# A change to a kernel

A Trainium2 kernel in Tile. Each change is traced through the code before it is run; then its result is given, and at the end why.

## The inputs

From the reference program:

~~~python
D_MODEL = 1024
BATCH = 1
SEQ = 1024
DEPTH = 2
N_HEADS = 16
N_KV_HEADS = 2
HEAD_DIM = 64
GROUP = N_HEADS // N_KV_HEADS
ROT_DIM = HEAD_DIM // 4
ROPE_THETA = 500000.0
WINDOW = 128
BLOCK = 128
CONV_CH = D_MODEL // 2
CONV_WIDTH = 31
D_FF = -(-(8 * D_MODEL) // (3 * 256)) * 256
EPS = 1e-6
Q_W = N_HEADS * HEAD_DIM
KV_W = N_KV_HEADS * HEAD_DIM
IN_W = Q_W + 2 * KV_W + 2 * CONV_CH + 2 * D_MODEL
SPLITS = tuple(int(s) for s in np.cumsum([Q_W, KV_W, KV_W, CONV_CH, CONV_CH, D_MODEL])[:])
kernel_name = "hybrid_swa_sink_conformer_gated"
_drawn_inputs = setup_inputs
def setup_inputs(seed: int = 0) -> dict:
    key = jax.random.key(seed)
    ks = jax.random.split(key, 16)
    f32 = jnp.float32
    def nrm(k, shape, scale):
        return jax.random.normal(k, shape, f32) * scale
    return {
        "x": nrm(ks[0], (BATCH, SEQ, D_MODEL), 1.0),
        "norm_mix": 1.0 + nrm(ks[1], (DEPTH, D_MODEL), 0.02),
        "w_in": nrm(ks[2], (DEPTH, D_MODEL, IN_W), D_MODEL ** -0.5),
        "q_norm": 1.0 + nrm(ks[3], (DEPTH, HEAD_DIM), 0.02),
        "k_norm": 1.0 + nrm(ks[4], (DEPTH, HEAD_DIM), 0.02),
        "sinks": nrm(ks[5], (DEPTH, N_HEADS), 0.5),
        "conv_w": nrm(ks[6], (DEPTH, CONV_WIDTH, CONV_CH), CONV_WIDTH ** -0.5),
        "conv_b": nrm(ks[7], (DEPTH, CONV_CH), 0.02),
        "conv_ln_g": 1.0 + nrm(ks[8], (DEPTH, CONV_CH), 0.02),
        "conv_ln_b": nrm(ks[9], (DEPTH, CONV_CH), 0.02),
        "w_conv_out": nrm(ks[10], (DEPTH, CONV_CH, D_MODEL), CONV_CH ** -0.5),
        "w_out": nrm(ks[11], (DEPTH, D_MODEL, D_MODEL), D_MODEL ** -0.5),
        "norm_ffn": 1.0 + nrm(ks[12], (DEPTH, D_MODEL), 0.02),
        "w_gate_up": nrm(ks[13], (DEPTH, D_MODEL, 2 * D_FF), D_MODEL ** -0.5),
        "w_down": nrm(ks[14], (DEPTH, D_FF, D_MODEL), D_FF ** -0.5),
    }
def setup_inputs(seed=0):
    import zlib
    import numpy as np
    out = dict(_drawn_inputs(seed))
    spreads = {}
    factors = {'norm_mix': 4.544,
     'q_norm': 8.0,
     'k_norm': 8.0,
     'sinks': 28.707,
     'conv_b': 3.132,
     'conv_ln_g': 5.149,
     'conv_ln_b': 5.727,
     'norm_ffn': 2.893}
    for name, (base, spread) in spreads.items():
        noise = np.random.default_rng([zlib.crc32(name.encode()), seed]).standard_normal(out[name].shape)
        drawn = base * np.exp(spread * noise) if base else spread * noise
        out[name] = __import__('jax').numpy.asarray(drawn.astype(out[name].dtype))
    for name, factor in factors.items():
        out[name] = (out[name] * factor).astype(out[name].dtype)
    return out
~~~

## The kernel

This version passes the check below. Parts that the changes do not touch are left out, as marked.

~~~python
import heapq
import itertools
from contextlib import ExitStack
import numpy as np
import concourse.bass as bass
import concourse.tile as tile
from concourse import mybir
from concourse.masks import make_identity
from concourse._compat import with_exitstack
F32 = mybir.dt.float32
F32R = mybir.dt.float32r
U32 = mybir.dt.uint32
AF = mybir.ActivationFunctionType
ALU = mybir.AluOpType
AX = mybir.AxisListType
PSUM = bass.MemoryType.PSUM
DRAM = bass.MemoryType.DRAM
P = 128
T = 1024
D = 1024
DEPTH = 2
KD = D // P
NB = T // P
HD = 64
NH = 16
CC = 4
CW = 31
DFF = 2816
NF = DFF // P
EPS = 1e-6
NEG = -1.0e30
HALF = 512
V_GM = 0
V_GF = 8
V_GQ = 16
V_GK = 17
V_CB = 18
V_LG = 22
V_LB = 26
V_CWT = 30
V_SK = V_CWT + CC * CW
NV = V_SK + NH
W_Q, W_K, W_V, W_U, W_UG, W_GA, W_GB = 0, 8, 9, 10, 14, 18, 26
@with_exitstack
def trunk(ctx, tc, xT, win, wcv, wout, wgu, wdn, vecs, cosT, sinT, outT):
    nc = tc.nc
    def pool(name, bufs=1, space=None, stack=None):
        kw = dict(name=name, bufs=bufs, reuse_waits="tile")
        if space is not None:
            kw["space"] = space
        if space is DRAM:
            kw.pop("reuse_waits")
        return (stack or ctx).enter_context(tc.tile_pool(**kw))
    cst = pool("cst")
    hlp = pool("hl")
    wp = pool("w")
    tp = pool("t")
    sm = pool("sm", 2)
    dp = pool("dp", 1, DRAM)
    psm = pool("psm", 1, PSUM)
    order = ctx.enter_context(tc.manual_schedule(engines=MAN))
    ident = cst.tile([P, P], F32, name="ident")
    make_identity(nc, ident)
    onesD = cst.tile([P, 1], F32, name="onesD")
    nc.gpsimd.memset(onesD, 1.0 / D)
    onesC = cst.tile([P, 1], F32, name="onesC")
    nc.gpsimd.memset(onesC, 1.0 / HALF)
    onesmat = cst.tile([P, P], F32, name="onesmat")
    nc.gpsimd.memset(onesmat, 1.0)
    meanmat = cst.tile([P, P], F32, name="meanmat")
    nc.gpsimd.memset(meanmat, 1.0 / HALF)
    blk1 = cst.tile([P, 2], F32, name="blk1")
    nc.gpsimd.memset(blk1, 0.0)
    nc.gpsimd.memset(blk1[0:HD, 0:1], 1.0)
    nc.gpsimd.memset(blk1[HD:P, 1:2], 1.0)
    mprev = cst.tile([P, P], F32, name="mprev")
    nc.gpsimd.memset(mprev, 1.0)
    nc.gpsimd.affine_select(out=mprev, in_=mprev, pattern=[[1, P]], compare_op=ALU.is_gt,
                            fill=0.0, base=0, channel_multiplier=-1)
    mneg = cst.tile([P, P], F32, name="mneg")
    nc.gpsimd.memset(mneg, 0.0)
    nc.gpsimd.affine_select(out=mneg, in_=mneg, pattern=[[-1, P]], compare_op=ALU.is_ge,
                            fill=NEG, base=0, channel_multiplier=1)
    mhalf = cst.tile([P, 16], F32, name="mhalf")
    nc.gpsimd.memset(mhalf, -0.5)
    vec = []
    for l in range(DEPTH):
        v = cst.tile([P, NV], F32, name=f"vec{l}")
        if l == 0:
            nc.scalar.dma_start(v, vecs[l])
        vec.append(v)
    ct = cst.tile([P, T], F32, name="ct")
    st_ = cst.tile([P, T], F32, name="st_")
    wseq = []
    wends = []
    for l in range(DEPTH):
        for j in INPROJ:
            wseq.append((win[l, j], KD * P))
        for i in range(8):
            wseq.append((wcv[l, i], CC * P))
        for e in range(KD):
            wseq.append((wout[l, e], KD * P))
        for group in FGROUPS:
            for f in group:
                wseq.append((wgu[l, f], KD * P))
                wseq.append((wgu[l, NF + f], KD * P))
            prev = FGROUPS[FGROUPS.index(group) - 1] if group[0] else ()
            for f in prev:
                wseq.append((wdn[l, f], D))
        for f in FGROUPS[-1]:
            wseq.append((wdn[l, f], D))
        wends.append(len(wseq))
    raws, ready, given = [], [], [0, 0, 0]
    extra = []
    def fetch(limit=len(wseq)):
        while given[2] < limit and given[2] <= given[0] + (AHEAD2 if extra else AHEAD) + 1:
            src, n = wseq[given[2]]
            raw = wp.tile([P, n], F32, tag="raw", bufs=WRAW, name="raw")
            nc.sync.dma_start(raw, src)
            raws.append(raw)
            given[2] += 1
        while given[1] < given[2] and given[1] <= given[0] + (AHEAD2 if extra else AHEAD):
            n = wseq[given[1]][1]
            raw = raws.pop(0)
            more = extra and given[1] < extra[1] and given[1] % 2
            if more:
                wh = extra[0].tile([P, n], F32R, tag="wh2", bufs=2, name="wh2")
                wl = extra[0].tile([P, n], F32R, tag="wl2", bufs=2, name="wl2")
            else:
                wh = wp.tile([P, n], F32R, tag="wh", bufs=WHI, name="wh")
                wl = wp.tile([P, n], F32R, tag="wl", bufs=WLO, name="wl")
            nc.scalar.copy(wh, raw)
            nc.gpsimd.tensor_tensor(out=wl, in0=raw, in1=wh.bitcast(F32), op=ALU.subtract)
            ready.append((wh, wl))
            given[1] += 1
    def next_w():
        fetch()
        given[0] += 1
        return ready.pop(0)
    clock = [0]
    events = []
    serial = itertools.count()
    def at(when, fn):
        heapq.heappush(events, (when, next(serial), fn))
    def after(n, fn):
        at(clock[0] + n, fn)
    busy = set()
    turn = [0]
    def when_free(bank, n, fn):
        def go():
            if bank in busy:
                after(0.25, go)
            else:
                fn()
        after(n, go)
    def tick():
        clock[0] += 1
        while events and events[0][0] <= clock[0]:
            heapq.heappop(events)[2]()
    def flush():
        while events:
            heapq.heappop(events)[2]()
    def mm3(ps, w, wc, x, first, last):
        wh, wl = w
        xh, xl = x
        for j, (a, b) in enumerate(((wh, xh), (wh, xl), (wl, xh))):
            for n in range(2):
                sl = slice(n * HALF, (n + 1) * HALF)
                nc.tensor.matmul(ps[:, sl], a[:, wc], b[:, sl],
                                 start=first and j == 0, stop=last and j == 2)
    def pstile(wide=False):
        turn[0] = (turn[0] + 1) % 3 if wide else 0
        if wide and turn[0] == 2:
            return psm.tile([P, 4, 2 * P], F32, tag="S", bufs=1, name="ps").rearrange("p a b -> p (a b)")
        return psm.tile([P, T], F32, tag="ps", bufs=2, name="ps")
    def ps_pT(name):
        return psm.tile([P, HALF], F32, tag="pT", bufs=1, name=name)
    def ps_o(name):
        return psm.tile([P, HALF], F32, tag="po", bufs=1, name=name)
    def dense(xs, wide=False):
        w = next_w()
        ps = pstile(wide)
        n = len(xs)
        for k in range(n):
            mm3(ps, w, slice(k * P, (k + 1) * P), xs[k], k == 0, k == n - 1)
            if k < n - 1:
                tick()
        return ps
    def t4(name):
        return tp.tile([P, T], F32, tag="t4", bufs=T4, name=name)
    def pair(tag_i):
        h = hlp.tile([P, T], F32R, tag="hl", bufs=16, name=f"h{tag_i}")
        l_ = hlp.tile([P, T], F32R, tag="hl", bufs=16, name=f"l{tag_i}")
        return h, l_
    def split_plain(x, i):
        h, l_ = pair(i)
        nc.scalar.copy(h, x)
        nc.vector.tensor_tensor(out=l_, in0=x, in1=h.bitcast(F32), op=ALU.subtract)
        return h, l_
    def split_g(x, g, i):
        h, l_ = pair(i)
        nc.scalar.activation(h, x, AF.Copy, scale=g)
        nc.vector.scalar_tensor_tensor(out=l_, in0=x, scalar=g, in1=h.bitcast(F32),
                                       op0=ALU.mult, op1=ALU.subtract)
        return h, l_
    def sumsq(acc, x, e, first=False, add=None):
        sq = acc if e == 0 else t4("sq")
        if first:
            nc.gpsimd.tensor_tensor(out=sq, in0=x, in1=x, op=ALU.mult)
        else:
            nc.scalar.activation(sq, x, AF.Square)
        if e > 0:
            (add or nc.gpsimd).tensor_tensor(out=acc, in0=acc, in1=sq, op=ALU.add)
    def tokmean(pss, acc, ones):
        for b in range(NB):
            nc.tensor.matmul(pss[:, b:b + 1], acc[:, b * P:(b + 1) * P], ones, start=True, stop=True)
        return pss[:, 0:NB]
    def rsqrt_eps(pss, out):
        tmp = sm.tile([P, NB], F32, tag="rse", name="rse")
        nc.vector.tensor_scalar(out=tmp, in0=pss, scalar1=1.0, scalar2=EPS, op0=ALU.mult, op1=ALU.add)
        nc.gpsimd.tensor_tensor(out=out, in0=tmp, in1=mhalf[:, 0:NB], op=ALU.pow)
        return tmp
    def diag(r):
        dg = t4("dg")
        nc.vector.tensor_tensor(out=dg.rearrange("p (b c) -> p b c", b=NB),
                                in0=ident.unsqueeze(1).broadcast_to([P, NB, P]),
                                in1=r.unsqueeze(2).broadcast_to([P, NB, P]), op=ALU.mult)
        return dg
    def bcast_half(pb, dg, out, n):
        sl = slice(n * HALF, (n + 1) * HALF)
        nc.tensor.matmul(pb, onesmat, dg[:, sl], start=True, stop=True)
        nc.scalar.copy(out[:, sl], pb)
    xsp = None
    for l in range(DEPTH):
        vl = vec[l]
        def V(c, n=1):
            return vl[:, c:c + n]
        acc = t4("acc")
        xs = []
        if l == 0:
            ins = ExitStack()
            ip = pool("ip", 1, None, ins)
            xin = [ip.tile([P, T], F32, name=f"xi{e}") for e in range(KD)]
            with tc.manual_schedule(engines={mybir.EngineType.SP}):
                fetch(1)
                for e in range(KD):
                    nc.sync.dma_start(xin[e], xT[e])
                    if e == 0:
                        fetch(2)
                nc.sync.dma_start(vec[1], vecs[1])
                nc.sync.dma_start(ct, cosT)
                nc.sync.dma_start(st_, sinT)
        for e in range(KD):
            x = xin[e] if l == 0 else xacc[e]
            if l > 0:
                nc.sync.dma_start(xsp[e], x)
            xs.append(split_g(x, V(V_GM + e), f"x{e}"))
            sumsq(acc, x, e, l == 0, nc.vector if l == 0 else None)
        if l == 0:
            ins.close()
        if l > 0:
            extra.clear()
            ffn.close()
        mix = ExitStack()
        mp = pool("mp", 1, None, mix)
        e64 = mp.tile([P, NB], F32, name="e64")
        R = mp.tile([P, T], F32, name="R")
        lsum = mp.tile([P, T], F32, name="lsum")
        yd = [dp.tile([P, T], F32, name=f"yd{l}_{c}") for c in range(CC)]
        zd = [dp.tile([P, T], F32, name=f"zd{l}_{c}") for c in range(CC)]
        mA = [dp.tile([P, T], F32, name=f"mA{l}_{i}") for i in range(8)]
        sB = [dp.tile([P, T], F32, name=f"sB{l}_{i}") for i in range(8)]
        att = ExitStack()
        ap_ = pool("ap", 1, None, att)
        rot = ap_.tile([P, T], F32, name="rot")
        nc.gpsimd.memset(rot, 0.0)
        def norm_a():
            rtok = sm.tile([P, NB], F32, tag="rtok", name="rtok")
            msx = rsqrt_eps(tokmean(ps_o("pss"), acc, onesD), rtok)
            nc.vector.tensor_scalar(out=e64, in0=msx, scalar1=HD * EPS, scalar2=None, op0=ALU.mult)
            dg = diag(rtok)
            [when_free('pT', 3 + 2 * n, lambda n=n: bcast_half(ps_pT("pb"), dg, R, n)) for n in range(2)]
        def inproj():
            return dense(xs)
        def rope(src):
            for h in range(2):
                o = h * HD
                nc.sync.dma_start(rot[o:o + 8], src[o + 8:o + 16])
                nc.sync.dma_start(rot[o + 8:o + 16], src[o:o + 8])
            nc.gpsimd.tensor_tensor(out=src, in0=src, in1=ct, op=ALU.mult)
            nc.gpsimd.tensor_tensor(out=rot, in0=rot, in1=st_, op=ALU.mult)
        def headnorm(sq, f):
            pss = ps_o("pssh")
            for b in range(NB):
                nc.tensor.matmul(pss[:, 2 * b:2 * b + 2], sq[:, b * P:(b + 1) * P], blk1,
                                 start=True, stop=True)
            ssb = sm.tile([P, NB, 2], F32, tag="ssb", name="ssb")
            nc.vector.tensor_tensor(out=ssb, in0=pss[:, 0:16].rearrange("p (b h) -> p b h", h=2),
                                    in1=e64.unsqueeze(2).broadcast_to([P, NB, 2]), op=ALU.add)
            nc.gpsimd.tensor_tensor(out=f, in0=ssb.rearrange("p b h -> p (b h)"), in1=mhalf, op=ALU.pow)
            return ssb
        def rope_add(src):
            nc.vector.tensor_tensor(out=src, in0=src, in1=rot, op=ALU.add)
        kh = [ap_.tile([P, T], F32R, name=f"kh{h}") for h in range(2)]
        kl = [ap_.tile([P, T], F32R, name=f"kl{h}") for h in range(2)]
        vv = ap_.tile([P, NB, 2, P], F32R, name="vv")
        def keys(ps):
# ... lines 308 to 312 left out
            f8 = sm.tile([P, 16], F32, tag="f8", name="f8")
            def norm():
                fk = sm.tile([P, 16], F32, tag="fk", name="fk")
                headnorm(sq, fk)
                nc.vector.tensor_scalar(out=f8, in0=fk, scalar1=8.0, scalar2=None, op0=ALU.mult)
# ... lines 318 to 331 left out
            def back(g, kdv, h):
                pk = ps_o("pk")
                for b in range(4):
                    nc.tensor.transpose(pk[:, b * P:(b + 1) * P], kdv[:, 2 * b + h, :], ident)
                sl = slice(g * HALF, (g + 1) * HALF)
                nc.scalar.copy(kh[h][:, sl], pk)
                nc.vector.tensor_tensor(out=kl[h][:, sl], in0=pk, in1=kh[h][:, sl].bitcast(F32),
                                        op=ALU.subtract)
# ... lines 340 to 346 left out
            def turn(g):
                pt = ps_pT("ptv")
                for b in range(4):
                    bb = 4 * g + b
                    nc.tensor.transpose(pt[:, b * P:(b + 1) * P], v32[:, bb * P:(bb + 1) * P], ident)
                ptv = pt.rearrange("p (b h d) -> p b h d", b=4, h=2)
                vs = vv[:, 4 * g:4 * g + 4]
                for h in range(2):
                    nc.scalar.copy(vs[:, :, h, 0:HD], ptv[:, :, h, :])
                    nc.vector.tensor_tensor(out=vs[:, :, h, HD:P], in0=ptv[:, :, h, :],
                                            in1=vs[:, :, h, 0:HD].bitcast(F32), op=ALU.subtract)
# ... lines 358 to 361 left out
        def conv_u(c, ps):
            ur = t4("ur")
            nc.vector.tensor_tensor(out=ur, in0=ps, in1=R, op=ALU.mult)
            held_u[c] = ur
        def conv_g(c, ps):
            ug = t4("ug")
            nc.vector.tensor_tensor(out=ug, in0=ps, in1=R, op=ALU.mult)
            nc.scalar.activation(ug, ug, AF.Sigmoid)
            a = ap_.tile([P, T + CW - 1], F32, tag="a", bufs=2, name="a")
            nc.gpsimd.memset(a[:, 0:CW - 1], 0.0)
            nc.gpsimd.tensor_tensor(out=a[:, CW - 1:], in0=held_u.pop(c), in1=ug, op=ALU.mult)
            after(6, lambda: avals.update({c: a}))
        def conv_taps():
            for c in range(CC):
# ... lines 376 to 379 left out
                y = ap_.tile([P, T], F32, tag="y", bufs=1, name="y")
# ... lines 381 to 397 left out
        def tap(when):
            if next(taps):
                conv_done[0] += 1
                when += TS
            else:
                when += 0.5
            if conv_done[0] < CC * CW:
                at(when, lambda: tap(when))
            else:
                when_free('pT', LN1, ln_mean)
        def ln_mean():
            ys = {}
            def load(c):
                ys[c] = ap_.tile([P, T], F32, tag="a", bufs=2, name="y")
                nc.sync.dma_start(ys[c], yd[c])
            def mean(n):
                sl = slice(n * HALF, (n + 1) * HALF)
                pb = ps_pT("pmu")
                nc.tensor.matmul(pb, meanmat, lsum[:, sl], start=True, stop=True)
                nc.scalar.copy(lsum[:, sl], pb)
            def center(c):
                y = ys[c]
                nc.vector.tensor_tensor(out=y, in0=y, in1=lsum, op=ALU.subtract)
                sq = s2 if c == 0 else t4("sq")
                nc.scalar.activation(sq, y, AF.Square)
                nc.sync.dma_start(yd[c], y)
                if c > 0:
                    after(2, lambda: nc.vector.tensor_tensor(out=s2, in0=s2, in1=sq, op=ALU.add))
                if c < 2:
                    load(c + 2)
            def var():
                rln = sm.tile([P, NB], F32, tag="rln", name="rln")
                rsqrt_eps(tokmean(ps_o("pssl"), s2, onesC), rln)
                load(0)
                load(1)
                def spread():
                    dg = diag(rln)
                    for n in range(2):
                        when_free('pT', 1.5 + 2 * n, lambda n=n: bcast_half(ps_pT("pb"), dg, lsum, n))
# ... lines 437 to 439 left out
            def out(c):
                y = ys[c]
                nc.vector.tensor_tensor(out=y, in0=y, in1=lsum, op=ALU.mult)
                nc.scalar.activation(y, y, AF.Silu, bias=V(V_LB + c), scale=V(V_LG + c))
                nc.sync.dma_start(zd[c], y)
                if c < 2:
                    load(c + 2)
            s2 = ap_.tile([P, T], F32, tag="y", bufs=1, name="s2")
# ... lines 448 to 455 left out
        def queries(i, ps):
# ... lines 457 to 461 left out
            fq = sm.tile([P, 16], F32, tag="fq", bufs=3, name="fq")
            nfq = sm.tile([P, 16], F32, tag="nfq", bufs=3, name="nfq")
            sr = sm.tile([P, NB, 2], F32, tag="sr", bufs=3, name="sr")
            qs = [ap_.tile([P, T], F32R, tag="qs", bufs=QSB, name=f"qs{h}") for h in range(2)]
            def norm():
                ssb = headnorm(sq, fq)
                def finish():
                    nc.vector.tensor_scalar(out=nfq, in0=fq, scalar1=-1.0, scalar2=None, op0=ALU.mult)
                    nc.vector.tensor_tensor(out=sr.rearrange("p b h -> p (b h)"),
                                            in0=ssb.rearrange("p b h -> p (b h)"), in1=fq, op=ALU.mult)
                    nc.vector.tensor_tensor(
                        out=sr, in0=sr,
                        in1=V(V_SK + 2 * i, 2).unsqueeze(1).broadcast_to([P, NB, 2]), op=ALU.mult)
                after(5, finish)
            def split():
                rope_add(q32)
                for h in range(2):
                    hi = slice(h * HD, (h + 1) * HD)
                    lo = slice((1 - h) * HD, (2 - h) * HD)
                    nc.scalar.copy(qs[h][hi], q32[hi])
                for h in range(2):
                    hi = slice(h * HD, (h + 1) * HD)
                    lo = slice((1 - h) * HD, (2 - h) * HD)
                    after(1.5 + h, lambda hi=hi, lo=lo, h=h: nc.vector.tensor_tensor(
                        out=qs[h][lo], in0=q32[hi], in1=qs[h][hi].bitcast(F32), op=ALU.subtract))
# ... lines 487 to 490 left out
        def unit_s(i, j):
            fq, nfq, sr, qs = qready[i]
            hk = i // 4
            if j == 0:
                Av[i] = ap_.tile([P, T], F32, tag="A", bufs=AB, name="A")
            S = psm.tile([P, 4, 2 * P], F32, tag="S", bufs=1, name="S")
# ... lines 497 to 503 left out
            sc = ap_.tile([P, 4, P + 1], F32, tag="sc", bufs=SCB, name="sc")
# ... lines 505 to 507 left out
            den = sm.tile([P, 4], F32, tag="den", bufs=3, name="den")
            def top():
# ... lines 510 to 515 left out
                mx = sm.tile([P, 4], F32, tag="mx", name="mx")
                nc.vector.tensor_reduce(out=mx, in_=sc, axis=AX.X, op=ALU.max)
                nm = sm.tile([P, 4], F32, tag="nm", name="nm")
# ... lines 519 to 522 left out
            def norm():
                ri = sm.tile([P, 4], F32, tag="ri", name="ri")
                nc.vector.reciprocal(ri, den)
                for n in range(4):
                    nc.scalar.activation(sc[:, n, 0:P], sc[:, n, 0:P], AF.Copy, scale=ri[:, n:n + 1])
# ... lines 528 to 530 left out
        def unit_t(i, j, sc):
            busy.add('pT')
            pt = ps_pT("pT").rearrange("p (n q) -> p n q", n=4)
            for n in range(4):
                nc.tensor.transpose(pt[:, n], sc[:, n, 0:P], ident)
            ph = ap_.tile([P, 4, P], F32R, tag="ph", bufs=1, name="ph")
            nc.scalar.copy(ph, pt)
            pl = ap_.tile([P, 4, P], F32R, tag="pl", bufs=1, name="pl")
            after(0.6, lambda: masks(i, j, pt, ph, pl))
        def masks(i, j, pt, ph, pl):
            nc.vector.tensor_tensor(out=pl, in0=pt, in1=ph.bitcast(F32), op=ALU.subtract)
            busy.remove('pT')
            own = []
            for k, src in enumerate((ph, pl)):
                mo = ap_.tile([P, 4, P], F32R, tag=f"mo{k}", bufs=1, name="mo")
                nc.gpsimd.affine_select(out=mo, in_=src.bitcast(F32), pattern=[[0, 4], [1, P]],
                                        compare_op=ALU.is_ge, fill=0.0, base=0, channel_multiplier=-1)
                own.append(mo)
                nc.gpsimd.affine_select(out=src, in_=src.bitcast(F32), pattern=[[0, 4], [-1, P]],
                                        compare_op=ALU.is_gt, fill=0.0, base=0, channel_multiplier=1)
            when_free('po', AD - 0.6, lambda: unit_o(i, j, own, (ph, pl)))
        def unit_o(i, j, own, prv):
            hk = i // 4
            A = Av[i]
# ... lines 555 to 566 left out
            sh = sm.tile([P, 2, P], F32, tag="sh", bufs=1, name="sh")
            nc.scalar.copy(sh[0:HD], pov[HD:P, :, 0, :])
            nc.scalar.copy(sh[HD:P], pov[0:HD, :, 1, :])
            av = A[:, 2 * j * P:(2 * j + 2) * P].rearrange("p (b q) -> p b q", b=2)
            def add():
                for h in range(2):
                    hs = slice(h * HD, (h + 1) * HD)
                    nc.vector.tensor_tensor(out=av[hs], in0=pov[hs, :, h, :], in1=sh[hs], op=ALU.add)
                busy.remove('po')
                done_o.add((i, j))
            after(1.2, add)
        gheld = {}
        def gate(ps):
            g = t4("g")
            nc.vector.tensor_tensor(out=g, in0=ps, in1=R, op=ALU.mult)
            nc.scalar.activation(g, g, AF.Sigmoid)
            return g
        done_o = set()
        def mul_a(i):
            if (i, 3) not in done_o:
                after(1, lambda: mul_a(i))
                return
            g = gheld.pop(i)
            nc.gpsimd.tensor_tensor(out=g, in0=g, in1=Av.pop(i), op=ALU.mult)
            nc.sync.dma_start(mA[i], g)
        wk, wv = next_w(), next_w()
        psk = pstile()
        psv = psm.tile([P, 4, 2 * P], F32, tag="S", bufs=1, name="psv").rearrange("p a b -> p (a b)")
# ... lines 595 to 617 left out
        for idx, j in enumerate(INPROJ[2:-TAIL]):
# ... lines 619 to 623 left out
            if idx == 2:
                start = clock[0] + S0
                for n in range(32):
                    at(start + SP * n, lambda n=n: unit_s(n // 4, n % 4))
            tick()
        while events:
            tick()
        assert conv_done[0] == CC * CW
        dve.close()
        att.close()
        zp_s = ExitStack()
        zp = pool("zp", 1, None, zp_s)
        zs = []
        for c in range(CC):
            z = zp.tile([P, T], F32, tag="z", bufs=4, name="z")
            nc.sync.dma_start(z, zd[c])
            zh = zp.tile([P, T], F32R, name=f"zh{c}")
            nc.scalar.copy(zh, z)
            zl = zp.tile([P, T], F32R, name=f"zl{c}")
            nc.vector.tensor_tensor(out=zl, in0=z, in1=zh.bitcast(F32), op=ALU.subtract)
            zs.append((zh, zl))
        for j in INPROJ[-TAIL:]:
            project(j)
            tick()
        ms = []
        for i in range(8):
            ga = zp.tile([P, T], F32, tag="ga", bufs=3, name="ga")
            nc.sync.dma_start(ga, mA[i])
            gb = zp.tile([P, T], F32, tag="gb", bufs=3, name="gb")
            nc.sync.dma_start(gb, sB[i])
            ps = dense(zs, True)
            nc.vector.tensor_tensor(out=gb, in0=ps, in1=gb, op=ALU.mult)
            nc.vector.tensor_tensor(out=gb, in0=gb, in1=ga, op=ALU.add)
            ms.append(split_plain(gb, f"m{i}"))
        zp_s.close()
        mix.close()
        ffn = ExitStack()
        fp = pool("fp", 1, None, ffn)
        extra[:] = [fp, wends[l]]
        xacc = [fp.tile([P, T], F32, name=f"xa{e}") for e in range(KD)]
        for e in range(KD):
            nc.sync.dma_start(xacc[e], xT[e] if l == 0 else xsp[e])
            ps = dense(ms, True)
            nc.vector.tensor_tensor(out=xacc[e], in0=xacc[e], in1=ps, op=ALU.add)
            tick()
        acc = t4("acc")
        xs = []
        for e in range(KD):
            xs.append(split_g(xacc[e], V(V_GF + e), f"f{e}"))
            sumsq(acc, xacc[e], e, False, nc.vector if e == KD - 1 else None)
        R = fp.tile([P, T], F32, name="R")
        def fnorm():
            rtok = sm.tile([P, NB], F32, tag="rtok", name="rtok")
            rsqrt_eps(tokmean(ps_o("pss"), acc, onesD), rtok)
            dg = diag(rtok)
            for n in range(2):
                after(4 + 2 * n, lambda n=n: bcast_half(ps_pT("pb"), dg, R, n))
        after(FN, fnorm)
        def down(group, acts, last=False):
            wds = [next_w() for _ in group]
            n = len(group)
            for e in range(KD):
                we = slice(e * P, (e + 1) * P)
                if last and e == KD - 1:
                    for h in range(2):
                        sl = slice(h * HALF, (h + 1) * HALF)
                        ps = (ps_pT, ps_o)[h]("pl")
                        prods = [(wds[c][i][:, we], acts[c][j][:, sl])
                                 for c in range(n) for i, j in ((0, 0), (0, 1), (1, 0))]
                        for k, (w, x) in enumerate(prods):
                            nc.tensor.matmul(ps, w, x, start=k == 0, stop=k == 3 * n - 1)
                        nc.vector.tensor_tensor(out=xacc[e][:, sl], in0=xacc[e][:, sl], in1=ps, op=ALU.add)
                        nc.sync.dma_start(outT[e][:, sl], xacc[e][:, sl])
                    continue
                ps = pstile(True)
                for c in range(n):
                    mm3(ps, wds[c], we, acts[c], c == 0, c == n - 1)
                nc.vector.tensor_tensor(out=xacc[e], in0=xacc[e], in1=ps, op=ALU.add)
                if last:
                    nc.sync.dma_start(outT[e], xacc[e])
                tick()
        pend = None
        for group in FGROUPS:
            acts = []
            for f in group:
                psg = dense(xs, True)
                tick()
                psu = dense(xs, True)
                tick()
                def evac(psg=psg, psu=psu, acts=acts):
                    g = t4("g")
                    nc.vector.tensor_tensor(out=g, in0=psg, in1=R, op=ALU.mult)
                    nc.scalar.activation(g, g, AF.Silu)
                    u = t4("u")
                    nc.vector.tensor_tensor(out=u, in0=psu, in1=R, op=ALU.mult)
                    nc.gpsimd.tensor_tensor(out=g, in0=g, in1=u, op=ALU.mult)
                    ah = fp.tile([P, T], F32R, tag="ah", bufs=2 * G, name="ah")
                    nc.scalar.copy(ah, g)
                    al = fp.tile([P, T], F32R, tag="al", bufs=2 * G, name="al")
                    nc.vector.tensor_tensor(out=al, in0=g, in1=ah.bitcast(F32), op=ALU.subtract)
                    acts.append((ah, al))
                evac()
            if pend is not None:
                down(*pend)
            pend = (group, acts)
        if l == DEPTH - 1:
            down(*pend, last=True)
            ffn.close()
        else:
            down(*pend)
            xsp = [dp.tile([P, T], F32, name=f"xsp{e}") for e in range(KD)]
G = 2
FGROUPS = [tuple(range(f, min(f + G, NF))) for f in range(0, NF, G)]
# ... lines 737 to 740 left out
INPROJ = [W_K, W_V, _u[0], _ug[0], 0, _u[1], _ug[1], 1, _gb[0], _u[2], 2, _ug[2], _ga[0], 3, _gb[1], _ga[1],
          4, _u[3], _ga[2], 5, _ug[3], _ga[3], 6, _gb[2], _ga[4], 7, _gb[3], _ga[5], _gb[4], _gb[5],
          _ga[6], _ga[7], _gb[6], _gb[7]]
_E = mybir.EngineType
MAN = {_E.PE}
AB = 2
AHEAD = 1
AHEAD2 = 2
TD, AD = 7.5, 5.5
S0 = 16
SP = 6.0
TAIL = 2
T1, T2, SCB = 2.2, 3.5, 2
QSP = 7
TS = 1.42
LN1 = 7
LC = (0, 2, 7, 9)
NA = 2
NV_ = 7
FN = 6
QN = 5
QSB = 4
WRAW, WHI, WLO, T4 = 2, 3, 2, 4
def _tables():
    inv = (500000.0 ** (-np.arange(0, 16, 2) / 16)).astype(np.float32)
    ang = np.arange(T, dtype=np.float32)[:, None] * inv[None, :]
    c = np.cos(ang.astype(np.float64)).astype(np.float32).T
    s = np.sin(ang.astype(np.float64)).astype(np.float32).T
    ct = np.ones((P, T), np.float32)
    st = np.zeros((P, T), np.float32)
    for o in (0, HD):
        ct[o:o + 8] = c
        ct[o + 8:o + 16] = c
        st[o:o + 8] = -s
        st[o + 8:o + 16] = s
    return ct, st
def _tiles(w, k, n):
    L = w.shape[0]
    return np.ascontiguousarray(
        w.reshape(L, k, P, n, P).transpose(0, 3, 2, 1, 4).reshape(L, n, P, k * P))
def _layout(i):
    i = {k: np.asarray(v) for k, v in i.items()}
    vecs = np.zeros((DEPTH, P, NV), np.float32)
    for l in range(DEPTH):
        v = vecs[l]
        v[:, V_GM:V_GM + 8] = i["norm_mix"][l].reshape(8, P).T
        v[:, V_GF:V_GF + 8] = i["norm_ffn"][l].reshape(8, P).T
        v[:, V_GQ] = np.tile(i["q_norm"][l], 2)
        v[:, V_GK] = np.tile(i["k_norm"][l], 2)
# ... lines 790 to 794 left out
    ct, st = _tables()
    return dict(
        xT=np.ascontiguousarray(i["x"][0].T).reshape(KD, P, T),
# ... lines 798 to 800 left out
        wgu=_tiles(i["w_gate_up"], KD, 2 * NF),
        wdn=np.ascontiguousarray(i["w_down"]).reshape(DEPTH, NF, P, D),
        vecs=vecs, cosT=ct, sinT=st,
    )
def kernel(**inputs):
# ... lines 806 to 810 left out
    for name, a in arrays.items():
        args[name] = nc.dram_tensor(name, a.shape, F32, kind="ExternalInput").ap()
    args["outT"] = nc.dram_tensor("outT", (KD, P, T), F32, kind="ExternalOutput").ap()
# ... lines 814 to 818 left out
~~~

## The check

Each version is built for the chip and then run in the instruction-level simulator with its race detector on. The run must end, and the outputs must be finite and agree with the reference within bounds. A version can fail by a data race, a semaphore race, a deadlock, NaN or inf, wrong values, a read of memory that it has not written, or a refusal by the build. The simulator fills memory that was never written with NaN and refuses most reads of bytes that still belong to an earlier tile. Tile gives a tile its slot at its first write; tiles of one tag take their slots in the order in which the code first writes them, while other ready work may be reordered; a deadlock over slots is found when the kernel is built.

## Change 1, to the kernel above

~~~diff
--- before.py
+++ after.py
@@ -44,20 +44,20 @@
 @with_exitstack
 def trunk(ctx, tc, xT, win, wcv, wout, wgu, wdn, vecs, cosT, sinT, outT):
     nc = tc.nc
-    def pool(name, bufs=1, space=None, stack=None):
+    def pool(name, bufs=1, space=None, stack=None, side=None):
         kw = dict(name=name, bufs=bufs, reuse_waits="tile")
+        if side is not None:
+            kw["side"] = side
         if space is not None:
             kw["space"] = space
         if space is DRAM:
             kw.pop("reuse_waits")
         return (stack or ctx).enter_context(tc.tile_pool(**kw))
     cst = pool("cst")
-    hlp = pool("hl")
-    wp = pool("w")
     tp = pool("t")
     sm = pool("sm", 2)
     dp = pool("dp", 1, DRAM)
-    psm = pool("psm", 1, PSUM)
+    hlp = wp = psm = None
     order = ctx.enter_context(tc.manual_schedule(engines=MAN))
     ident = cst.tile([P, P], F32, name="ident")
     make_identity(nc, ident)
@@ -89,8 +89,6 @@
         if l == 0:
             nc.scalar.dma_start(v, vecs[l])
         vec.append(v)
-    ct = cst.tile([P, T], F32, name="ct")
-    st_ = cst.tile([P, T], F32, name="st_")
     wseq = []
     wends = []
     for l in range(DEPTH):
@@ -100,35 +98,22 @@
             wseq.append((wcv[l, i], CC * P))
         for e in range(KD):
             wseq.append((wout[l, e], KD * P))
-        for group in FGROUPS:
-            for f in group:
-                wseq.append((wgu[l, f], KD * P))
-                wseq.append((wgu[l, NF + f], KD * P))
-            prev = FGROUPS[FGROUPS.index(group) - 1] if group[0] else ()
-            for f in prev:
-                wseq.append((wdn[l, f], D))
-        for f in FGROUPS[-1]:
-            wseq.append((wdn[l, f], D))
         wends.append(len(wseq))
     raws, ready, given = [], [], [0, 0, 0]
-    extra = []
+    part = [0]
     def fetch(limit=len(wseq)):
-        while given[2] < limit and given[2] <= given[0] + (AHEAD2 if extra else AHEAD) + 1:
+        limit = min(limit, wends[part[0]])
+        while given[2] < limit and given[2] <= given[0] + AHEAD + 1:
             src, n = wseq[given[2]]
             raw = wp.tile([P, n], F32, tag="raw", bufs=WRAW, name="raw")
             nc.sync.dma_start(raw, src)
             raws.append(raw)
             given[2] += 1
-        while given[1] < given[2] and given[1] <= given[0] + (AHEAD2 if extra else AHEAD):
+        while given[1] < given[2] and given[1] <= given[0] + AHEAD:
             n = wseq[given[1]][1]
             raw = raws.pop(0)
-            more = extra and given[1] < extra[1] and given[1] % 2
-            if more:
-                wh = extra[0].tile([P, n], F32R, tag="wh2", bufs=2, name="wh2")
-                wl = extra[0].tile([P, n], F32R, tag="wl2", bufs=2, name="wl2")
-            else:
-                wh = wp.tile([P, n], F32R, tag="wh", bufs=WHI, name="wh")
-                wl = wp.tile([P, n], F32R, tag="wl", bufs=WLO, name="wl")
+            wh = wp.tile([P, n], F32R, tag="wh", bufs=WHI, name="wh")
+            wl = wp.tile([P, n], F32R, tag="wl", bufs=WLO, name="wl")
             nc.scalar.copy(wh, raw)
             nc.gpsimd.tensor_tensor(out=wl, in0=raw, in1=wh.bitcast(F32), op=ALU.subtract)
             ready.append((wh, wl))
@@ -137,6 +122,57 @@
         fetch()
         given[0] += 1
         return ready.pop(0)
+    fw = None
+    pieces = []
+    def piece(src, n=HALF):
+        hi = fw.tile([P, n], F32R, tag="phi", bufs=NPC, name="phi")
+        nc.scalar.copy(hi, src)
+        lo = fw.tile([P, n], F32R, tag="plo", bufs=NPC, name="plo")
+        nc.gpsimd.tensor_tensor(out=lo, in0=src, in1=hi.bitcast(F32), op=ALU.subtract)
+        return hi, lo
+    def wraw(src, n=KD * P):
+        r = fw.tile([P, n], F32, tag="fraw", bufs=3, name="fraw")
+        nc.sync.dma_start(r, src)
+        return r
+    def fsum():
+        return fw.tile([P, HALF], F32, tag="fs", bufs=4, name="fs")
+    def stream(l):
+        c0, c1 = slice(0, HALF), slice(HALF, 2 * HALF)
+        sub = lambda o, a, b, op=ALU.subtract: nc.vector.tensor_tensor(out=o, in0=a, in1=b, op=op)
+        for f in range(NF):
+            g, u = wraw(wgu[l, f]), wraw(wgu[l, NF + f])
+            if f < NCL:
+                for r in (g, u):
+                    for c in (c0, c1):
+                        yield piece(r[:, c])
+                continue
+            yield piece(g[:, c0])
+            s1, s2 = fsum(), fsum()
+            sub(s1, u[:, c0], u[:, c1], ALU.add)
+            sub(s2, s1, g[:, c0])
+            yield piece(s2)
+            s3 = fsum()
+            sub(s3, g[:, c0], u[:, c0])
+            yield piece(s3)
+            yield piece(s1)
+            yield piece(u[:, c1])
+            yield piece(g[:, c1])
+            s4 = fsum()
+            sub(s4, g[:, c1], s2)
+            yield piece(s4)
+        for eg in range(2):
+            for f in range(NF):
+                r = wraw(wdn[l, f][:, eg * HALF:(eg + 1) * HALF], HALF)
+                yield piece(r)
+    def ahead(n):
+        while len(pieces) < n:
+            p = next(fstream, None)
+            if p is None:
+                return
+            pieces.append(p)
+    def next_p():
+        ahead(PAHEAD)
+        return pieces.pop(0)
     clock = [0]
     events = []
     serial = itertools.count()
@@ -235,9 +271,15 @@
         vl = vec[l]
         def V(c, n=1):
             return vl[:, c:c + n]
-        acc = t4("acc")
-        xs = []
+        psx = ExitStack()
+        psm = pool("psm", 1, PSUM, psx)
+        part[0] = l
         if l == 0:
+            acc = t4("acc")
+            xs = []
+            rgt = ExitStack()
+            wp = pool("w", 1, None, rgt, "right")
+            hlp = pool("hl", 1, None, rgt, "right")
             ins = ExitStack()
             ip = pool("ip", 1, None, ins)
             xin = [ip.tile([P, T], F32, name=f"xi{e}") for e in range(KD)]
@@ -248,21 +290,17 @@
                     if e == 0:
                         fetch(2)
                 nc.sync.dma_start(vec[1], vecs[1])
-                nc.sync.dma_start(ct, cosT)
-                nc.sync.dma_start(st_, sinT)
-        for e in range(KD):
-            x = xin[e] if l == 0 else xacc[e]
-            if l > 0:
-                nc.sync.dma_start(xsp[e], x)
-            xs.append(split_g(x, V(V_GM + e), f"x{e}"))
-            sumsq(acc, x, e, l == 0, nc.vector if l == 0 else None)
-        if l == 0:
+            for e in range(KD):
+                x = xin[e]
+                xs.append(split_g(x, V(V_GM + e), f"x{e}"))
+                sumsq(acc, x, e, True, nc.vector)
             ins.close()
-        if l > 0:
-            extra.clear()
-            ffn.close()
         mix = ExitStack()
         mp = pool("mp", 1, None, mix)
+        ct = mp.tile([P, T], F32, name="ct")
+        st_ = mp.tile([P, T], F32, name="st_")
+        nc.sync.dma_start(ct, cosT)
+        nc.sync.dma_start(st_, sinT)
         e64 = mp.tile([P, NB], F32, name="e64")
         R = mp.tile([P, T], F32, name="R")
         lsum = mp.tile([P, T], F32, name="lsum")
@@ -657,83 +695,208 @@
             ms.append(split_plain(gb, f"m{i}"))
         zp_s.close()
         mix.close()
-        ffn = ExitStack()
-        fp = pool("fp", 1, None, ffn)
-        extra[:] = [fp, wends[l]]
-        xacc = [fp.tile([P, T], F32, name=f"xa{e}") for e in range(KD)]
+        lft = ExitStack()
+        fw = pool("fw", 1, None, lft)
+        fstream = stream(l)
+        xst = ExitStack()
+        xp = pool("xp", 1, None, xst)
+        xacc = [xp.tile([P, T], F32, name=f"xa{e}") for e in range(KD)]
+        xsp = [dp.tile([P, T], F32, name=f"xs{l}_{e}") for e in range(KD)]
+        actd = [dp.tile([P, T], F32, name=f"act{l}_{f}") for f in range(NF)]
         for e in range(KD):
-            nc.sync.dma_start(xacc[e], xT[e] if l == 0 else xsp[e])
+            nc.sync.dma_start(xacc[e], xT[e] if l == 0 else xnx[e])
             ps = dense(ms, True)
+            if e >= KD - 3:
+                ahead(2 * (e - KD + 4))
             nc.vector.tensor_tensor(out=xacc[e], in0=xacc[e], in1=ps, op=ALU.add)
+            nc.sync.dma_start(xsp[e], xacc[e])
             tick()
+        rgt.close()
+        psx.close()
+        rgt = ExitStack()
+        psf = ExitStack()
+        fps = pool("fps", 1, PSUM, psf)
+        def bank(name="b"):
+            return fps.tile([P, HALF], F32, tag="b", bufs=8, name=name)
+        def prod(ps, a, ai, bh, bl, first, last):
+            ah, al = a
+            for j, (w, x) in enumerate(((ah, bh), (ah, bl), (al, bh))):
+                nc.tensor.matmul(ps, w[:, ai * P:(ai + 1) * P], x, start=first and j == 0,
+                                 stop=last and j == 2, skip_group_check=True)
+        def prod4(ps, a, b, first, last):
+            for k in range(4):
+                prod(ps, a, k, b[0][:, k], b[1][:, k], first and k == 0, last and k == 3)
+        bp = pool("bp", 1, None, rgt, "right")
+        B = {}
+        for n in ("11", "21", "22"):
+            B[n] = [bp.tile([P, 4, HALF], F32R, name=f"B{n}{w}") for w in "hl"]
         acc = t4("acc")
-        xs = []
+        b12 = ExitStack()
+        b12p = pool("b12", 1, None, b12, "right")
+        B["12"] = [b12p.tile([P, 4, HALF], F32R, name=f"B12{w}") for w in "hl"]
         for e in range(KD):
-            xs.append(split_g(xacc[e], V(V_GF + e), f"f{e}"))
-            sumsq(acc, xacc[e], e, False, nc.vector if e == KD - 1 else None)
+            x, g = xacc[e], V(V_GF + e)
+            for n in range(2):
+                bh, bl = (t[:, e % 4] for t in B[f"{1 + e // 4}{1 + n}"])
+                sl = slice(n * HALF, (n + 1) * HALF)
+                nc.scalar.activation(bh, x[:, sl], AF.Copy, scale=g)
+                nc.vector.scalar_tensor_tensor(out=bl, in0=x[:, sl], scalar=g, in1=bh.bitcast(F32),
+                                               op0=ALU.mult, op1=ALU.subtract)
+            sumsq(acc, x, e, False, nc.vector if e == KD - 1 else None)
+        xst.close()
+        fst = ExitStack()
+        btp = pool("bt", 1, None, fst)
+        fp = pool("fp", 1, None, fst)
         R = fp.tile([P, T], F32, name="R")
         def fnorm():
             rtok = sm.tile([P, NB], F32, tag="rtok", name="rtok")
-            rsqrt_eps(tokmean(ps_o("pss"), acc, onesD), rtok)
+            rsqrt_eps(tokmean(bank("pss"), acc, onesD), rtok)
             dg = diag(rtok)
             for n in range(2):
-                after(4 + 2 * n, lambda n=n: bcast_half(ps_pT("pb"), dg, R, n))
+                after(4 + 2 * n, lambda n=n: bcast_half(bank("pb"), dg, R, n))
         after(FN, fnorm)
-        def down(group, acts, last=False):
-            wds = [next_w() for _ in group]
-            n = len(group)
-            for e in range(KD):
-                we = slice(e * P, (e + 1) * P)
-                if last and e == KD - 1:
-                    for h in range(2):
-                        sl = slice(h * HALF, (h + 1) * HALF)
-                        ps = (ps_pT, ps_o)[h]("pl")
-                        prods = [(wds[c][i][:, we], acts[c][j][:, sl])
-                                 for c in range(n) for i, j in ((0, 0), (0, 1), (1, 0))]
-                        for k, (w, x) in enumerate(prods):
-                            nc.tensor.matmul(ps, w, x, start=k == 0, stop=k == 3 * n - 1)
-                        nc.vector.tensor_tensor(out=xacc[e][:, sl], in0=xacc[e][:, sl], in1=ps, op=ALU.add)
-                        nc.sync.dma_start(outT[e][:, sl], xacc[e][:, sl])
-                    continue
-                ps = pstile(True)
-                for c in range(n):
-                    mm3(ps, wds[c], we, acts[c], c == 0, c == n - 1)
-                nc.vector.tensor_tensor(out=xacc[e], in0=xacc[e], in1=ps, op=ALU.add)
-                if last:
-                    nc.sync.dma_start(outT[e], xacc[e])
+        def spread(k):
+            y = []
+            for e in (k, k + 4):
+                t = t4("y")
+                nc.sync.dma_start(t, xsp[e])
+                nc.scalar.activation(t, t, AF.Copy, scale=V(V_GF + e))
+                y.append(t)
+            (y11, y12), (y21, y22) = [(t[:, 0:HALF], t[:, HALF:T]) for t in y]
+            t1 = fsum()
+            nc.vector.tensor_tensor(out=t1, in0=y12, in1=y11, op=ALU.subtract)
+            t2 = fsum()
+            nc.vector.tensor_tensor(out=t2, in0=y22, in1=t1, op=ALU.subtract)
+            t3 = fsum()
+            nc.vector.tensor_tensor(out=t3, in0=y22, in1=y12, op=ALU.subtract)
+            t4_ = fsum()
+            nc.vector.tensor_tensor(out=t4_, in0=t2, in1=y21, op=ALU.subtract)
+            for n, t in (("t2", t2), ("t3", t3), ("t1", t1), ("t4", t4_)):
+                bh, bl = (w[:, k] for w in B[n])
+                nc.scalar.copy(bh, t)
+                nc.vector.tensor_tensor(out=bl, in0=t, in1=bh.bitcast(F32), op=ALU.subtract)
+        def finish(f, g, u):
+            nc.scalar.activation(g, g, AF.Silu)
+            nc.gpsimd.tensor_tensor(out=g, in0=g, in1=u, op=ALU.mult)
+            nc.sync.dma_start(actd[f], g)
+        h0, h1 = slice(0, HALF), slice(HALF, T)
+        for f in range(NCL):
+            gu = [t4("g"), t4("u")]
+            held = []
+            for m in range(2):
+                bs = [bank(), bank()]
+                held.append(bs)
+                for kk in range(2):
+                    a = next_p()
+                    for k in range(4):
+                        for n in range(2):
+                            bb = B[f"{1 + kk}{1 + n}"]
+                            prod(bs[n], a, k, bb[0][:, k], bb[1][:, k], kk == 0 and k == 0, kk == 1 and k == 3)
+                        tick()
+            for m, bs in enumerate(held):
+                for n, sl in enumerate((h0, h1)):
+                    nc.vector.tensor_tensor(out=gu[m][:, sl], in0=bs[n], in1=R[:, sl], op=ALU.mult)
+            finish(f, *gu)
+            if f == 0:
+                for n in ("t1", "t2", "t3", "t4"):
+                    B[n] = [btp.tile([P, 4, HALF], F32R, name=f"B{n}{w}") for w in "hl"]
+                for k in range(4):
+                    spread(k)
+        b12.close()
+        fq = pool("fq", 1, None, fst)
+        def half(name):
+            return fq.tile([P, HALF], F32, tag="c", bufs=4, name=name)
+        for f in range(NCL, NF):
+            g, u = t4("g"), t4("u")
+            b1 = bank()
+            prod4(b1, next_p(), B["11"], True, False)
+            s = half("s")
+            nc.scalar.copy(s, b1)
+            b6 = bank()
+            prod4(b6, next_p(), B["t2"], True, True)
+            u2 = half("u2")
+            nc.vector.tensor_tensor(out=u2, in0=b6, in1=s, op=ALU.add)
+            b7 = bank()
+            prod4(b7, next_p(), B["t3"], True, True)
+            u3 = half("u3")
+            nc.vector.tensor_tensor(out=u3, in0=b7, in1=u2, op=ALU.add)
+            b5 = bank()
+            prod4(b5, next_p(), B["t1"], True, False)
+            nc.vector.tensor_tensor(out=u[:, h1], in0=b5, in1=u3, op=ALU.add)
+            b4 = bank()
+            prod4(b4, next_p(), B["t4"], True, True)
+            nc.vector.tensor_tensor(out=u[:, h0], in0=u3, in1=b4, op=ALU.subtract)
+            nc.vector.tensor_tensor(out=u, in0=u, in1=R, op=ALU.mult)
+            prod4(b1, next_p(), B["21"], False, True)
+            nc.vector.tensor_tensor(out=g[:, h0], in0=b1, in1=R[:, h0], op=ALU.mult)
+            prod4(b5, next_p(), B["22"], False, True)
+            nc.vector.tensor_tensor(out=g[:, h1], in0=b5, in1=u2, op=ALU.add)
+            nc.vector.tensor_tensor(out=g[:, h1], in0=g[:, h1], in1=R[:, h1], op=ALU.mult)
+            finish(f, g, u)
+        fst.close()
+        rgt.close()
+        dst = ExitStack()
+        fa = pool("fa", 1, None, dst)
+        rgt = ExitStack()
+        if l < DEPTH - 1:
+            wp = pool("w", 1, None, rgt, "right")
+            hlp = pool("hl", 1, None, rgt, "right")
+            xnx = [dp.tile([P, T], F32, name=f"xn{e}") for e in range(KD)]
+            xs = []
+            acc = t4("acc")
+        heads = {}
+        def act(f):
+            a = fa.tile([P, T], F32, tag="al", bufs=2, name="al")
+            nc.sync.dma_start(a, actd[f])
+            ah = fa.tile([P, T], F32R, tag="ah", bufs=FL + 1, name="ah")
+            nc.scalar.copy(ah, a)
+            al = fa.tile([P, T], F32R, tag="am", bufs=FL + 1, name="am")
+            nc.vector.tensor_tensor(out=al, in0=a, in1=ah.bitcast(F32), op=ALU.subtract)
+            return ah, al
+        acts = []
+        todo = [(eg, f) for eg in range(2) for f in range(NF)]
+        def more(n):
+            while len(acts) < n and todo:
+                acts.append(act(todo.pop(0)[1]))
+        def done(e, pe):
+            x = t4("x")
+            nc.sync.dma_start(x, xsp[e])
+            for n, sl in enumerate((h0, h1)):
+                nc.vector.tensor_tensor(out=x[:, sl], in0=x[:, sl], in1=pe[n], op=ALU.add)
+                if l == DEPTH - 1:
+                    nc.sync.dma_start(outT[e][:, sl], x[:, sl])
+            if l < DEPTH - 1:
+                nc.sync.dma_start(xnx[e], x)
+                vn = vec[l + 1]
+                xs.append(split_g(x, vn[:, V_GM + e:V_GM + e + 1], f"x{e}"))
+                sumsq(acc, x, e, False, nc.vector if e == KD - 1 else None)
+        for eg in range(2):
+            bs = {(e, n): bank() for e in range(4) for n in range(2)}
+            for f in range(NF - FL):
+                more(2)
+                w, a = next_p(), acts.pop(0)
+                for e in range(4):
+                    for j, (wi, xi) in enumerate(((0, 0), (0, 1), (1, 0))):
+                        for n, sl in enumerate((h0, h1)):
+                            nc.tensor.matmul(bs[e, n], w[wi][:, e * P:(e + 1) * P], a[xi][:, sl],
+                                             start=f == 0 and j == 0, stop=False, skip_group_check=True)
+            more(FL)
+            ws, xa = [next_p() for _ in range(FL)], [acts.pop(0) for _ in range(FL)]
+            for e in range(4):
+                for n, sl in enumerate((h0, h1)):
+                    for i in range(FL):
+                        for j, (wi, xi) in enumerate(((0, 0), (0, 1), (1, 0))):
+                            nc.tensor.matmul(bs[e, n], ws[i][wi][:, e * P:(e + 1) * P], xa[i][xi][:, sl],
+                                             start=False, stop=i == FL - 1 and j == 2, skip_group_check=True)
+                done(4 * eg + e, [bs[e, 0], bs[e, 1]])
                 tick()
-        pend = None
-        for group in FGROUPS:
-            acts = []
-            for f in group:
-                psg = dense(xs, True)
-                tick()
-                psu = dense(xs, True)
-                tick()
-                def evac(psg=psg, psu=psu, acts=acts):
-                    g = t4("g")
-                    nc.vector.tensor_tensor(out=g, in0=psg, in1=R, op=ALU.mult)
-                    nc.scalar.activation(g, g, AF.Silu)
-                    u = t4("u")
-                    nc.vector.tensor_tensor(out=u, in0=psu, in1=R, op=ALU.mult)
-                    nc.gpsimd.tensor_tensor(out=g, in0=g, in1=u, op=ALU.mult)
-                    ah = fp.tile([P, T], F32R, tag="ah", bufs=2 * G, name="ah")
-                    nc.scalar.copy(ah, g)
-                    al = fp.tile([P, T], F32R, tag="al", bufs=2 * G, name="al")
-                    nc.vector.tensor_tensor(out=al, in0=g, in1=ah.bitcast(F32), op=ALU.subtract)
-                    acts.append((ah, al))
-                evac()
-            if pend is not None:
-                down(*pend)
-            pend = (group, acts)
-        if l == DEPTH - 1:
-            down(*pend, last=True)
-            ffn.close()
-        else:
-            down(*pend)
-            xsp = [dp.tile([P, T], F32, name=f"xsp{e}") for e in range(KD)]
-G = 2
-FGROUPS = [tuple(range(f, min(f + G, NF))) for f in range(0, NF, G)]
+        dst.close()
+        lft.close()
+        psf.close()
+NCL = 2
+NPC = 8
+PAHEAD = 6
+FL = 3
 _u = [W_U + c for c in range(CC)]
 _ug = [W_UG + c for c in range(CC)]
 _ga = [W_GA + i for i in range(8)]
@@ -745,7 +908,6 @@
 MAN = {_E.PE}
 AB = 2
 AHEAD = 1
-AHEAD2 = 2
 TD, AD = 7.5, 5.5
 S0 = 16
 SP = 6.0
~~~

### Trace

1. The hunks in order.
- `pool` gains `side`. `hlp`, `wp` and `psm` become names bound per layer.
- `ct` and `st_` move to `mp`.
- `wseq` loses the FFN weights, and `fetch` is capped by `wends[part[0]]`.
- `piece`, `wraw`, `fsum` and `stream` make split FFN weights in pool `fw`: tags `phi`, `plo` (8 slots), `fraw` (3), `fs` (4).
- Layer 0 alone builds `xs` and `acc` at the top. Layer 1 takes them from `done`.
- After the mixer, `xacc` is spilled to `xsp`, and PSUM is re-pooled as 8 one-bank tiles.
- Gate/up becomes 2 classical trips plus 20 seven-product trips. Activations go to DRAM `actd`.
- The down projection accumulates over all 22 chunks in 8 banks, twice.

2. Weight bookkeeping. Per layer `wseq` holds 34 + 8 + 8 entries, and the mixer takes 34, 8 and 8 with `next_w`. At the end of layer 0, `given` is 50 throughout, and both `raws` and `ready` are empty. `part[0] = l` raises the cap before layer 1's first `next_w`. `wp` is then the pool opened in layer 0's down stage, so no stale pool is written.

3. Is the seven-product algebra right? Rows are g (1) and u (2), and k-halves are c0 and c1. So A11 = `g[:, c0]`, A12 = `g[:, c1]`, A21 = `u[:, c0]`, A22 = `u[:, c1]`.
- Yield order: A11, s2 = A21+A22−A11, s3 = A11−A21, s1 = A21+A22, A22, A12, s4 = A12−s2.
- Take order: B11, t2, t3, t1, t4, B21, B22.
- `spread` gives t1 = B12−B11, t2 = B22−t1, t3 = B22−B12, t4 = t2−B21.
- u2 = P1+P6 and u3 = u2+P7. Then u[h1] = u3+s1·t1 and u[h0] = u3−A22·t4.
- g[h0] = P1+A12·B21, and g[h1] = u2+s1·t1+s4·B22.
Expanding u[h1]: A11B11 + (A21+A22−A11)(B22−B12+B11) + (A11−A21)(B22−B12) + (A21+A22)(B12−B11) = A21B12 + A22B22. That is the wanted block, and the others are the Winograd forms, so the values hold.

4. `b1` and `b5` are read in mid-group. `prod4(b1, …, True, False)` starts the bank, ACT copies it to `s`, and later `prod4(b1, …, False, True)` adds. Does anything clear the bits between? Each tile is [P, 512] fp32, which is 2048 bytes and a whole bank, and only the first matmul has `start`. The Trainium skill's PSUM page says `first_mm` clears only its own 2 KiB bank, and that a synchronised read in the middle of a group is allowed. Tile orders the later matmul behind the copy through the shared tile.

5. Piece counts. The stream makes 2·4 + 20·7 + 44 = 192 pieces. The loops take 8 + 140 + 44 = 192. For a classical `f` the order is g c0, g c1, u c0, u c1, and the loop over `m`, `kk` takes the same.

6. Can `phi` run out in program order? `ahead(2)`, `ahead(4)`, `ahead(6)` leave 6 pieces at the first `next_p`, and each call refills to 6 and pops one. The worst place is `ws = [next_p() for _ in range(FL)]`: at the third call 2 popped pieces have no matmul yet, plus 6 in the list, which makes 8. `NPC = 8` fits exactly.

7. Other slots.
- `fs`: s1, s2 and s3 make 3 live. `spread` uses 4 at a time, and after `f == 0` only 9 pieces exist. The ninth is A11 of f=2, yielded before its s1 is made, so no stream `fs` tile is live across `spread`.
- `fraw`: g and u of a trip are finished before the next trip's are asked for, so 3 slots serve.
- `t4` (4): in `done`, `acc`, `x` and `sq` make 3. In `spread`, `y` takes 2 per k.
- `c` (4): s, u2, u3. `ah`/`am` (4): at most 3 un-popped or in use.
- Down-stage `al` (2) holds only the raw load. No tag asks for more than it has, so no slot cycle appears.

8. Banks. In f=0: two banks for m=0, `pss` at tick 6, two for m=1, `pb` at ticks 10 and 12, 7 in all. `R` is written at ticks 10 and 12 of 16, ahead of the evacuation that reads it. A seven-product trip uses 5 banks. In down, 8 banks are held, and the second group's first writes follow the order in which `done` frees the first. `psx.close()` precedes `fps`: 2 + 4 + 1 + 1 = 8 banks before, 8 after.

9. Space. First the FFN peak with `btp` and `b12` both open: fw = 16384 + 16384 + 12288 + 8192 = 53248; btp 65536; R 4096; bp 49152; b12 16384. The sum is 198416? Adding again: 53248 + 65536 = 118784, + 4096 = 122880, + 49152 = 172032, + 16384 = 188416; the first figure was a slip.
The down stage gives fa 8192 + 16384 + 16384 = 40960, fw 53248, w 28672, hl 65536, again 188416.
The usable 208 KiB is about 212,800, leaving about 24,400. `t` takes 16384, leaving about 8,000. `cst` is about 4128 and the printed `sm` tags about 2464, 6592 together. About 1,400 bytes remain in these two stages for any `sm` tiles in left-out lines. The printed ones are mostly 16 to 64 bytes each, so the sum fits on what is printed.
The `xacc` stage adds 32768 to fw, w and hl: 180224, which is lower.

10. Pool nesting. On the left: fw, then xp closed, then btp, fp, fq closed, then fa closed, then fw. On the right: w and hl closed, bp then b12, b12 closed first, bp, then w and hl again. All last-in first-out. `mix` closes before `fw` opens.

11. Is every DRAM tile written before it is read? `xsp[e]` is written in the `xacc` loop and read by `spread` and `done`. `actd[f]` is written by `finish` for all 22 before `act` reads it. `xnx[e]` is written in layer 0's `done` and read by layer 1's `xT[e] if l == 0 else xnx[e]`. These are Tile's DRAM tiles, so the completion waits come from tile dependencies.

12. Operand rules. Each VectorE op has at most one PSUM input (`in0=b6, in1=s`; `in0=u3, in1=b4`; `in1=pe[n]`). GpSimd ops in `piece` and `finish` touch only SBUF. F32R operands come from converting writes on ACT, DVE or Pool. Partial tiles `u[:, h1]` and `u[:, h0]` are both written before `u` is read whole, and likewise g.

13. Layer hand-over. `done` writes `xs` (8 pairs, 16 `hl` slots) and `acc` with `vec[1]`, loaded in layer 0. Down order is e = 0..7 over the two groups, so `sumsq`'s `e == 0` starts `acc`. `ct` and `st_` are reloaded into `mp` in each layer before `rope`.

14. Forecast. No fault survives the trace. The riskiest new accesses are the accumulation resumed in `b1`/`b5` after a read, closed by the single `start` per bank, and the two tight sums: 8 of 8 `phi` slots and about 1.4 KB of SBUF in the two stages summed in step 9. Any left-out `sm` tiles and the builder's acceptance of `side` and `skip_group_check` stay unseen. A pass is the likelier result. If it fails, a build refusal for space comes first.

Verdict before the run: it passes the check (chance of passing: 77 in 100).

### Result

The version passed the check.

## Why change 1 passed

A near version read memory that it had not written, or went out of bounds:

~~~text
RuntimeError: Attempt to read data for sbuf tensor R_5613 (id: 744) accessed memory that's potentially conflicting with
  - hm5_4911 (line 228, id: 668)
  - lm5_4912 (line 229, id: 669)
~~~

From that version to this one:

~~~diff
--- before.py
+++ after.py
@@ -783,6 +783,8 @@
         for f in range(NCL):
             gu = [t4("g"), t4("u")]
+            held = []
             for m in range(2):
                 bs = [bank(), bank()]
+                held.append(bs)
                 for kk in range(2):
                     a = next_p()
@@ -792,4 +794,5 @@
                             prod(bs[n], a, k, bb[0][:, k], bb[1][:, k], kk == 0 and k == 0, kk == 1 and k == 3)
                         tick()
+            for m, bs in enumerate(held):
                 for n, sl in enumerate((h0, h1)):
                     nc.vector.tensor_tensor(out=gu[m][:, sl], in0=bs[n], in1=R[:, sl], op=ALU.mult)
~~~

Tile derives a dependency from the order in which the code emits accesses, so a read emitted before the write of `R` waits for nothing. `R` is written only by deferred events: `after(FN, fnorm)` with `FN = 6` fires at tick 6, and its `after(4 + 2 * n, …)` calls `bcast_half` at ticks 10 and 12.

Each `m` trip of the `f = 0` loop ticks 2 × 4 = 8 times. In the near version the evacuation with `in1=R[:, sl]` stood inside the `m` loop, so for `m = 0` it was emitted after tick 8, before either half of `R` had a writer. The message fits: `R` had been given bytes that last belonged to `hm5` and `lm5`, tiles of the closed `hlp` pool.

The passing version appends the banks to `held` and evacuates in `for m, bs in enumerate(held)` after 16 ticks, when both halves have been written in code order.

Holding them costs PSUM: two banks for `m = 0`, `pss`, two for `m = 1` and two `pb`, 7 of the 8 in tag `b`. The seven-product loop starts after 32 ticks, also past tick 12.

The deciding rule, that memory must be written before it is read, comes from the check and the message.

The trace in hindsight. The forecast was right. Step 8 decided it: it put the writes of `R` at ticks 10 and 12 of 16, ahead of the evacuation, and counted 7 banks, which is the spot where the near version broke. The 188416-byte sums, the 192 pieces and the 8 `phi` slots recount the same.

Step 9 left open whether left-out lines hold more `sm` tiles, and step 14 left `side` and `skip_group_check` open. The pass settles that the build accepts both and that the space suffices; it settles nothing about a chip.

To carry over. When a buffer is filled by deferred events counted in ticks, count the ticks emitted before its first reader in the new loop, and check that every write is emitted before that reader. Then count the PSUM banks held while the reader is delayed.
